# A change to a kernel

A Trainium2 kernel in raw Bass. Each change is traced through the code before it is run; then its result is given, and at the end why.

## The inputs

From the reference program:

~~~python
D_MODEL = 1024
BATCH = 1
SEQ = 256
DEPTH = 2
CTX_LEN = 256
GRID_W = 64
HEAD_DIM = 64
D_CONV = 256
CONV_W = 3
H_NA = 6
WIN_R_MAX = 8
WIN_C = 16
H_Q = 6
H_KV = 2
WINDOW = 128
BLK_Q = 128
ROPE_BASE = 10000.0
D_NA = H_NA * HEAD_DIM
D_SW = H_Q * HEAD_DIM
D_KV = H_KV * HEAD_DIM
D_MIX = D_CONV + D_NA + D_SW
N_BRANCH = 3
IN_COLS = 3 * D_CONV + 3 * D_NA + D_SW + 2 * D_KV + N_BRANCH * D_MODEL
N_GROUPS = 4
EXP_PER_GROUP = 8
N_EXPERTS = N_GROUPS * EXP_PER_GROUP
TOP_K = 2
D_EXPERT = 256
MOE_BLK = 256
EPS = 1e-6
NEG_INF = -1e30
kernel_name = "hybrid_conv_natten_swa_hmoe_dit"
_drawn_inputs = setup_inputs
def setup_inputs(seed: int = 0) -> dict:
    key = jax.random.key(seed)
    ks = jax.random.split(key, 26)
    f32 = jnp.float32
    def nrm(k, shape, scale):
        return jax.random.normal(k, shape, f32) * scale
    w_branch = jnp.concatenate([
        nrm(ks[12], (DEPTH, D_CONV, D_MODEL), D_CONV ** -0.5),
        nrm(ks[13], (DEPTH, D_NA, D_MODEL), D_NA ** -0.5),
        nrm(ks[14], (DEPTH, D_SW, D_MODEL), D_SW ** -0.5)], axis=1)
    return {
        "x": nrm(ks[0], (BATCH, SEQ, D_MODEL), 1.0),
        "c": nrm(ks[1], (BATCH, D_MODEL), 1.0),
        "ctx": nrm(ks[2], (BATCH, CTX_LEN, D_MODEL), 1.0),
        "c_ctx": nrm(ks[3], (D_MODEL,), 1.0),
        "w_mod": nrm(ks[4], (DEPTH, D_MODEL, 6 * D_MODEL), 0.5 * D_MODEL ** -0.5),
        "b_mod": nrm(ks[5], (DEPTH, 6 * D_MODEL), 0.02),
        "g_attn": 1.0 + nrm(ks[6], (DEPTH, D_MODEL), 0.05),
        "g_ffn": 1.0 + nrm(ks[7], (DEPTH, D_MODEL), 0.05),
        "w_in": nrm(ks[8], (DEPTH, D_MODEL, IN_COLS), D_MODEL ** -0.5),
        "conv_w": nrm(ks[9], (DEPTH, CONV_W, D_CONV), CONV_W ** -0.5),
        "rpb": nrm(ks[10], (DEPTH, H_NA, 2 * WIN_R_MAX - 1, 2 * WIN_C - 1), 0.1),
        "sinks": nrm(ks[11], (DEPTH, H_Q), 0.5),
        "w_branch": w_branch,
        "w_o": nrm(ks[15], (DEPTH, D_MODEL, D_MODEL), D_MODEL ** -0.5),
        "w_rg": nrm(ks[16], (DEPTH, D_MODEL, N_GROUPS), D_MODEL ** -0.5),
        "b_rg": nrm(ks[17], (DEPTH, N_GROUPS), 0.01),
        "w_re": nrm(ks[18], (DEPTH, D_MODEL, N_EXPERTS), D_MODEL ** -0.5),
        "b_re": nrm(ks[19], (DEPTH, N_EXPERTS), 0.01),
        "w_e_gate": nrm(ks[20], (DEPTH, N_EXPERTS, D_MODEL, D_EXPERT), D_MODEL ** -0.5),
        "w_e_up": nrm(ks[21], (DEPTH, N_EXPERTS, D_MODEL, D_EXPERT), D_MODEL ** -0.5),
        "w_e_down": nrm(ks[22], (DEPTH, N_EXPERTS, D_EXPERT, D_MODEL), D_EXPERT ** -0.5),
        "g_final": 1.0 + nrm(ks[23], (D_MODEL,), 0.05),
    }
def setup_inputs(seed=0):
    import zlib
    import numpy as np
    out = dict(_drawn_inputs(seed))
    spreads = {}
    factors = {'rpb': 23.741, 'sinks': 40.637, 'b_rg': 28.707, 'b_re': 7.946}
    for name, (base, spread) in spreads.items():
        noise = np.random.default_rng([zlib.crc32(name.encode()), seed]).standard_normal(out[name].shape)
        drawn = base * np.exp(spread * noise) if base else spread * noise
        out[name] = __import__('jax').numpy.asarray(drawn.astype(out[name].dtype))
    for name, factor in factors.items():
        out[name] = (out[name] * factor).astype(out[name].dtype)
    return out
~~~

## The kernel

This version passes the check below. Parts that the changes do not touch are left out, as marked.

~~~python
from contextlib import ExitStack
import numpy as np
import concourse.bass as bass
from concourse import mybir
P = 128
D = 1024
KD = D // P
SEQ, CTX, DEPTH = 256, 256, 2
NTOK = SEQ + CTX
GRID_W, HD, D_CONV, CONV_W = 64, 64, 256, 3
H_NA, WIN_R_MAX, WIN_C = 6, 8, 16
H_Q, H_KV, WINDOW = 6, 2, 128
D_NA, D_SW, D_KV = H_NA * HD, H_Q * HD, H_KV * HD
COL_NQ = 3 * D_CONV
COL_NV = COL_NQ + 2 * D_NA
COL_WQ = COL_NV + D_NA
COL_WK = COL_WQ + D_SW
COL_WV = COL_WK + D_KV
COL_G = COL_WV + D_KV
NG, EPG = 4, 8
NE = NG * EPG
NR = NG + NE
DE = 256
EPS = 1e-6
NEG = -1e30
ROPE_BASE = 10000.0
RPB_R, RPB_C = 2 * WIN_R_MAX - 1, 2 * WIN_C - 1
ROWS = SEQ // GRID_W
SCALE = HD ** -0.5
CW = 256
SLOTS = 6
UNROLL = 6
LOOPED = (NE - 8) // UNROLL
KU = 1
AHEAD = 4
CAP = 64
MAIN = NE * CAP
SPILL = [2 * NTOK // CAP, 2 * SEQ // CAP]
ROWS_D = MAIN + SPILL[0] * CAP
NBK = NTOK // CAP
# ... lines 41 to 44 left out
ALU = mybir.AluOpType
ACT = mybir.ActivationFunctionType
AX = mybir.AxisListType
CONST_COLS = dict(ident=P, upper=P, ones=P, rot=P, flip=P, cos=SEQ, sin=SEQ, mask_na=GRID_W,
                  mask_win=2 * SEQ, iota=NE, slot0=NE, thr=NBK - 1)
def constants():
# ... lines 51 to 76 left out
    c["iota"] = np.tile(np.arange(NE), (P, 1))
    c["slot0"] = np.tile(np.arange(NE) * CAP, (P, 1))
    c["thr"] = np.tile(np.arange(1, NBK) * CAP, (P, 1))
# ... lines 80 to 99 left out
PIECES = {("in", 7): 2, ("in", 8): 4, ("in", 9): 3}
def pieces(kind, index):
    if kind == "branch":
        return 3
    return PIECES.get((kind, index), 1)
STREAM = weight_stream()
AT = {key: j for j, key in enumerate(STREAM)}
LOADED = []
for _j, (_k, _l, _i) in enumerate(STREAM):
    LOADED.append((LOADED[_j - SLOTS] if _j >= SLOTS else 0) + 16 * pieces(_k, _i))
T_AH, T_AB, T_AC, T_NQ, T_WQ, T_NK, T_WK = 0, 2, 4, 6, 9, 12, 15
IN_TILES = {0: (0, 1), 1: (2, 3), 2: (4, 5), 3: (6, 7), 4: (8, 12), 5: (13, 14), 8: (9, 10), 9: (11, 15)}
def proj_outputs(l):
    out = [("bias", h, None) for h in range(H_NA)]
    for c in range(10):
        if c in IN_TILES:
            out += [("chan", c, t) for t in enumerate(IN_TILES[c])]
        else:
            out += [("val", c, tt) for tt in range(4)]
    return out
SPLIT = [(kind, l, c) for l in range(DEPTH) for kind, n in (("in", 10), ("gate", 12), ("wo", 4))
         for c in range(n)]
UNITS = KD // KU
UNIT0 = {key: UNITS * n for n, key in enumerate(SPLIT)}
OUTS = [proj_outputs(l) for l in range(DEPTH)]
N_OUT = len(OUTS[0])
def by_act(o):
    return OUTS[0][o][0] != "bias" and o % 2 == 0
N_ACT_OUT = sum(by_act(o) for o in range(N_OUT))
N_DVE_OUT = N_OUT - N_ACT_OUT
def out_count(l, o):
    mine = by_act(o)
    n = sum(by_act(q) == mine for q in range(o + 1))
    return mine, n + l * (N_ACT_OUT if mine else N_DVE_OUT)
def last_out(l, c):
    return l * N_OUT + 1 + max(o for o, x in enumerate(OUTS[l]) if x[0] != "bias" and x[1] == c)
def steps(l):
    out = [("na", h, False) for h in range(H_NA)] + [("win", h, False) for h in range(H_Q)]
    if l < DEPTH - 1:
        out += [("na", h, True) for h in range(H_NA)] + [("win", h, True) for h in range(H_Q)]
    return out
STEPS = [steps(l) for l in range(DEPTH)]
STEP0 = [0, len(STEPS[0])]
QT = [4, 2]
QN = [q * P for q in QT]
QT0 = [0, 4]
def lat_steps(l, s):
    return sum(not x[2] for k in range(l) for x in STEPS[k]) + sum(not x[2] for x in STEPS[l][:s + 1])
def width(l, s):
    family, _, on_ctx = STEPS[l][s]
    return (CTX if on_ctx else NTOK) + (family == "win")
SMALL = 16 * 6
def lin(i, first, per):
    return first if i is None else i * per + first
def program(nc, t, out):
    ctx = ExitStack()
    with ctx:
        def sb(name, shape, dt=F32):
            return ctx.enter_context(nc.sbuf_tensor(name, shape, dt))
        def sem(name):
            return ctx.enter_context(nc.semaphore(name))
        xd = nc.dram_tensor("dispatched", (ROWS_D, D), F32, kind="Internal").ap()
        yd = nc.dram_tensor("expert_rows", (ROWS_D, D), F32, kind="Internal").ap()
# ... lines 163 to 168 left out
        ring = sb("ring", [P, SLOTS, KD * CW])
        X = sb("X", [P, 4, D])
# ... lines 171 to 200 left out
        def tile(n, k=1):
            return arena[:, n:n + k, :].rearrange("p a b -> p (a b)")
# ... lines 203 to 219 left out
        S = [att[:, 1032 * b:1032 * b + 1032].rearrange("p (t c) -> p t c", t=2) for b in range(3)]
        PT = att[:, 3096:4120].rearrange("p (k q) -> p k q", k=4)
# ... lines 222 to 236 left out
        banks = ctx.enter_context(nc.psum_tensor("banks", [P, 8, 512], F32))
# ... lines 238 to 244 left out
        loaded = [sem(f"loaded{s}") for s in range(SLOTS)]
        cond_act = sem("cond_act")
        cond_ready = sem("cond_ready")
        mod_done = sem("mod_done")
# ... lines 249 to 259 left out
        w_lo_ready = sem("w_lo_ready")
# ... lines 261 to 283 left out
        gate_done = sem("gate_done")
        branch_done = sem("branch_done")
        sig_ready = sem("sig_ready")
        gated = sem("gated")
# ... lines 288 to 312 left out
        xeT_ready = sem("xeT_ready")
        e_gu_done = sem("e_gu_done")
        silu_ready = sem("silu_ready")
        hid_ready = sem("hid_ready")
        hid_turned = sem("hid_turned")
        hidT_ready = sem("hidT_ready")
        down_done = sem("down_done")
        y_out = sem("y_out")
        y_stored = [sem(f"y_stored{b}") for b in range(3)]
# ... lines 322 to 334 left out
        pool_seq = sem("pool_seq")
        def chunk(key):
            return ring[:, AT[key] % SLOTS, :].rearrange("p (k n) -> p k n", n=CW)
        def landed(eng, key, i=None):
            j = AT[key]
            eng.wait_ge(loaded[j % SLOTS], lin(i, LOADED[j], 16 * 3 * UNROLL // SLOTS))
        NORM_TILES = [[0, 1, 2, 3], [0, 1, 2, 3], [0, 1, 2, 3], [0, 1]]
        N0 = [0, 4, 8, 12, 14]
        MOD_BEFORE = [12, 20, 48, 48]
        E0 = [0, NE]
        ZEROED = 16 * (ROWS_D // P + (ROWS_D - MAIN) // P)
        def unit_read(u):
            kind, l, c = SPLIT[u // UNITS]
            if u % UNITS < UNITS - 1:
                return unit_done, (UNITS - 1) * (u // UNITS) + u % UNITS + 1
            if kind == "in":
                return proj_done, last_out(l, c)
            if kind == "gate":
                return gate_done, 24 * l + 2 * c + 2
            return wo_done, 4 * QT0[l] + QT[l] * (c + 1)
        def split_ahead(split, key, following):
            if key:
                for q in range(AHEAD, UNITS):
                    split(key, q)
            if following:
                for q in range(AHEAD):
                    split(following, q)
        X_BANK, H_BANK, GU_BANK, Y_BANK = (0, 6), (1, 7), (2, 3), (4, 5)
        def stores(n, b):
            return 32 * ((n - b + 2) // 3)
        def out_place(l, what, c, arg):
            if what == "val":
                return vals[:, arg, (c - 6) * CW:(c - 5) * CW], CW
            n = NTOK if arg[1] >= T_NK else QN[l]
            return arena[:, arg[1], 0:n], n
        block = ctx.enter_context(nc.Block())
        @block.sync
        def _(sp):
            def released(key, i=None):
                kind, l, c = key
                if kind == "mod":
                    return mod_done, 24 * l + c + 1
                if kind in ("in", "gate", "wo"):
                    return w_lo_ready, UNIT0[key] + UNITS
                if kind == "branch":
                    return branch_done, 24 * l + 6 * c + 6
                if kind in ("eg", "eu"):
                    return e_gu_done, lin(i, E0[l] + c + 1, UNROLL)
                return down_done, lin(i, E0[l] + c + 1, UNROLL)
            def load(j, i=None, e=None):
                kind, l, c = STREAM[j]
                dst = chunk(STREAM[j])
                if j >= SLOTS:
                    sp.wait_ge(*released(STREAM[j - SLOTS], i))
                done = loaded[j % SLOTS]
                if kind == "mod":
                    src = t["w_mod"][l].rearrange("(p k) n -> p k n", k=KD)[:, :, c * CW:(c + 1) * CW]
                    sp.dma_start(dst, src).then_inc(done, 16)
                elif kind in ("in", "gate"):
                    src = t["w_in"][l].rearrange("(p k) n -> p k n", k=KD)
                    if kind == "gate":
                        n, b = divmod(c, 3)
                        a = COL_G + b * D + n * CW
                        parts = [(0, a, CW)]
                    elif c <= 5:
                        parts = [(0, c * CW, CW)]
                    elif c == 6:
                        parts = [(0, COL_NV, CW)]
                    elif c == 7:
                        parts = [(0, COL_NV + CW, P), (P, COL_WV, P)]
                    else:
                        heads = [(0, 0), (0, 1), (1, 0), (1, 1)] if c == 8 else [(2, 0), (2, 1)]
                        parts = [(n * HD, COL_WQ + (g * 3 + tt) * HD, HD) for n, (tt, g) in enumerate(heads)]
                        if c == 9:
                            parts.append((P, COL_WK, P))
                    assert len(parts) == pieces(kind, c)
                    for to, fr, n in parts:
                        sp.dma_start(dst[:, :, to:to + n], src[:, :, fr:fr + n]).then_inc(done, 16)
                elif kind == "branch":
                    w = t["w_branch"][l][:, c * CW:(c + 1) * CW]
                    o2 = D_CONV + D_NA
                    sp.dma_start(dst[:, 0:5, :], w[0:o2].rearrange("(k p) n -> p k n", p=P)).then_inc(done, 16)
                    for g in range(2):
                        rows = w[o2 + g * 3 * HD:o2 + (g + 1) * 3 * HD]
                        sp.dma_start(dst[g * HD:(g + 1) * HD, 5:8, :],
                                     rows.rearrange("(t r) n -> r t n", r=HD)).then_inc(done, 16)
                elif kind == "wo":
                    src = t["w_o"][l].rearrange("(k p) n -> p k n", p=P)[:, :, c * CW:(c + 1) * CW]
                    sp.dma_start(dst, src).then_inc(done, 16)
                else:
                    name = {"eg": "w_e_gate", "eu": "w_e_up", "ed": "w_e_down"}[kind]
                    w = t[name][l, c] if e is None else t[name][l][bass.ds(e, 1)].rearrange("a r n -> (a r) n")
                    sp.dma_start(ring[:, j % SLOTS, :], w.rearrange("(p k) n -> p (k n)", p=P)).then_inc(done, 16)
            j = 0
            for l in range(DEPTH):
                first = AT[("eg", l, 4)]
                while j < first:
                    load(j)
                    j += 1
                with sp.Fori(0, LOOPED) as i:
                    for u in range(UNROLL):
                        e1, e0 = sp.snap(i * UNROLL + (4 + u)), sp.snap(i * UNROLL + (3 + u))
                        load(j, i, e1)
                        load(j + 1, i, e1)
                        load(j + 2, i, e0)
                        j += 3
                j = AT[("eg", l, NE - 4)]
                last = AT[("mod", 1, 13) if l == 0 else ("ed", l, NE - 1)]
                while j <= last:
                    load(j)
                    j += 1
                sp.wait_ge(meta_ready, l + 1)
                n_spill = sp.value_load(meta[0:1, 0:1], min_val=0, max_val=SPILL[l])
                with sp.If(n_spill > 0):
                    with sp.Fori(0, SPILL[l]) as b:
                        with sp.If(b < n_spill):
                            e = sp.value_load(meta[0:1, bass.ds(b + 1, 1)], min_val=0, max_val=NE - 1)
                            sp.wait_ge(spill_step[l], b * 9 + 1)
                            for dst, name in ((spill_gu[0], "w_e_gate"), (spill_gu[1], "w_e_up"),
                                              (spill_d, "w_e_down")):
                                w = t[name][l][bass.ds(e, 1)].rearrange("a r n -> (a r) n")
                                sp.dma_start(dst, w.rearrange("(p k) n -> p (k n)", p=P)).then_inc(spill_dma[l], 16)
            while j < len(STREAM):
                load(j)
                j += 1
        @block.gpsimd
        def _(pool):
            seq = [0]
            def link(ins):
                seq[0] += 1
                ins.then_inc(pool_seq, 1)
                pool.wait_ge(pool_seq, seq[0])
            def norm_tail(m):
                pool.wait_ge(shift_ready, m + 1)
                for tt in NORM_TILES[m][0::2]:
                    pool.wait_ge(h_scaled, N0[m] + tt + 1)
                    pool.tensor_tensor(htok[:, tt, :], htok[:, tt, :], mod_shift[tt // 2], ALU.add)\
                        .then_inc(h_even, 1)
            def zero_rows():
                zero = tile(T_AC, 2)
                pool.wait_ge(y_a_ready, 2)
                pool.memset(zero, 0.0).then_inc(zero_ready, 1)
                pool.wait_ge(zero_ready, 1)
                for dst, first in ((xd, 0), (yd, MAIN)):
                    for r in range(first // P, ROWS_D // P):
                        pool.dma_start(dst[r * P:(r + 1) * P, :], zero).then_inc(xd_zero, 16)
# ... lines 481 to 494 left out
            def merge(l):
                n = QN[l]
                pool.wait_ge(pv_done, STEP0[l] + len(STEPS[l]))
                for q in range(8):
                    pair, half = divmod(q, 2)
                    pool.wait_ge(gated, 24 * l + 6 * pair + 3 * half + 3)
                    s = [sig[2 * b + half][:, 0:n] for b in range(3)]
                    link(pool.tensor_tensor(mT[:, q, 0:n], s[0], s[1], ALU.add))
                    pool.tensor_tensor(mT[:, q, 0:n], mT[:, q, 0:n], s[2], ALU.add).then_inc(m_ready, 1)
            def residual(l):
                for c in range(4):
                    for tt in range(QT[l]):
                        r = c * QT[l] + tt
                        pool.wait_ge(upd_ready, 4 * QT0[l] + r + 1)
                        x = X[:, tt, c * CW:(c + 1) * CW]
                        pool.tensor_tensor(x, x, upd[r % 4], ALU.add).then_inc(x_attn, 1)
            def scatter(l):
                pool.wait_ge(slots_ready, l + 1)
                if l == 0:
                    pool.wait_ge(xd_zero, ZEROED)
                for tt in range(QT[l]):
                    for c in range(2):
                        pool.indirect_dma_start(
                            out=xd, out_offset=bass.IndirectOffsetOnAxis(ap=slots_u[:, c, tt:tt + 1], axis=0),
                            in_=htok[:, tt, :], in_offset=None).then_inc(scattered, 16)
            def combine(l):
                for b in range(3):
                    pool.wait_ge(y_stored[b], stores(E0[l] + NE, b))
                pool.wait_ge(rows_done, l + 1)
                for tt in range(QT[l]):
# ... lines 525 to 543 left out
        def _(pe):
            mm, turn = nc.tensor.matmul, nc.tensor.transpose
            def mod(l, c):
                if l == 0 and c == 0:
                    pe.wait_ge(cond_ready, 2)
                landed(pe, ("mod", l, c))
                m = 24 * l + c
                if m >= 4:
                    pe.wait_ge(mod_out, m - 3)
                w = chunk(("mod", l, c))
                for k in range(KD):
                    ins = mm(banks[:, 4 + (c + 2) % 4, 0:CW], cond_bc[:, k, :], w[:, k, :], start=k == 0, stop=k == KD - 1)
                ins.then_inc(mod_done, 1)
            def norm_turn(m):
                if m == 0:
                    pe.wait_ge(consts_in, 16)
                pe.wait_ge(mod_out, MOD_BEFORE[m])
                for n, tt in enumerate(NORM_TILES[m]):
                    pe.wait_ge(h_odd if tt % 2 else h_even, (N0[m] + n) // 2 + 1)
                    for half in range(2):
                        for q in range(4):
                            ins = turn(banks[:, 2 * n + half, q * P:(q + 1) * P], htok[:, tt, 4 * half + q::KD], ident)
                        ins.then_inc(h_turned, 1)
                pe.wait_ge(h_lo_ready, 2 * N0[m + 1])
            def split_units(key, outs, sides, done):
                for q in range(UNITS):
                    u = UNIT0[key] + q
                    pe.wait_ge(w_lo_ready, u + 1)
                    for out_ap, where in outs:
                        for kk in range(KU):
# ... lines 574 to 580 left out
            def chan_sides(n):
                def sides(buf, kk, k, half):
                    wh, wl = (w[:, buf, kk, half * P:(half + 1) * P] for w in (w_hi, w_lo))
                    return (wh, h_hi[:, k, 0:n]), (wh, h_lo[:, k, 0:n]), (wl, h_hi[:, k, 0:n])
                return sides
            def val_sides(buf, kk, k, tt):
                hh, hl = (h[:, k, tt * P:(tt + 1) * P] for h in (h_hi, h_lo))
                return (hh, w_hi[:, buf, kk, :]), (hl, w_hi[:, buf, kk, :]), (hh, w_lo[:, buf, kk, :])
            def project(l):
                def bank(o):
                    if o >= 8:
                        mine, count = out_count(l, o - 8)
                        pe.wait_ge(out_act if mine else out_dve, count)
                    return banks[:, o % 8, :]
# ... lines 595 to 610 left out
            def q_place(family, h):
                if family == "na":
                    return T_NQ + h // 2, HD * (h % 2)
                return T_WQ + h % 3, HD * (h // 3)
# ... lines 615 to 629 left out
            def turn_p(l, s):
                on_ctx = STEPS[l][s][2]
                g = STEP0[l] + s
                pe.wait_ge(p_ready, g + 1)
                if g:
                    pe.wait_ge(pt_dve, g)
                    pe.wait_ge(pt_act, g)
                for b in range(2):
                    for q in range(2 if on_ctx else 4):
                        ins = turn(banks[:, 4 + b, q * P:(q + 1) * P], S[s % 3][:, b, q * P:(q + 1) * P], ident)
                ins.then_inc(p_turned, 1)
# ... lines 641 to 653 left out
            def attention(l):
                n = len(STEPS[l])
                for s in range(-1, n + 2):
                    if s == 1:
                        pe.wait_ge(rope_done, 4 * (l + 1))
                    if s + 1 < n:
                        scores(l, s + 1)
                    if 0 <= s - 2 < n:
                        attend(l, s - 2)
                    if 0 <= s - 1 < n:
                        turn_p(l, s - 1)
            BRANCH = [(0, 1), (2, 3, 4), (5, 6, 7)]
            Y_TILE = [T_AH, T_AH + 1, T_NQ, T_NQ + 1, T_NQ + 2, T_WQ, T_WQ + 1, T_WQ + 2]
            def merge(l):
# ... lines 668 to 670 left out
                def bank(pair, r):
                    q = 12 * pair + r
                    if q >= 8:
                        pr, rr = divmod(q - 8, 12)
                        if rr < 6:
                            pe.wait_ge(sig_ready, 24 * l + 6 * pr + rr + 1)
                        else:
                            pe.wait_ge(gated, 24 * l + 6 * pr + rr - 6 + 1)
                    return banks[:, q % 8, 0:n]
                for pair in range(4):
# ... lines 681 to 685 left out
                    for half in range(2):
                        for b in range(3):
                            o = bank(pair, 6 + 3 * half + b)
                            for k in BRANCH[b]:
                                ins = mm(o, w[:, k, half * P:(half + 1) * P], arena[:, Y_TILE[k], 0:n],
                                         start=k == BRANCH[b][0], stop=k == BRANCH[b][-1])
                            ins.then_inc(branch_done, 1)
            def out_proj(l):
                pe.wait_ge(m_lo_ready, 8 * (l + 1))
                for c in range(4):
                    outs = []
                    for tt in range(QT[l]):
                        r = c * QT[l] + tt
                        if r >= 8:
                            pe.wait_ge(upd_ready, 4 * QT0[l] + r - 7)
                        outs.append((banks[:, r % 8, 0:CW], tt))
                    split_units(("wo", l, c), outs, val_sides, wo_done)
# ... lines 703 to 715 left out
            def ranks(l):
                pe.wait_ge(pick_ready, l + 1)
                for tt in range(QT[l]):
                    for u in range(tt + 1):
                        mm(banks[:, 1, tt * NE:(tt + 1) * NE], C["upper"] if u == tt else C["ones"], both[:, u, :],
                           start=u == 0, stop=u == tt)
                for u in range(QT[l]):
                    ins = mm(banks[:, 1, 4 * NE:5 * NE], C["ones"], both[:, u, :], start=u == 0, stop=u == QT[l] - 1)
                ins.then_inc(rank_done, 1)
            def hold():
                pe.nop().then_inc(pe_held, 1)
            def turn_x(b, f):
                for k in range(KD):
                    ins = turn(banks[:, X_BANK[f], k * CAP:(k + 1) * CAP], xe[b][:, k::KD], ident[0:CAP, 0:CAP])
                return ins
            def gate_up(b, f, wg, wu):
                for k in range(KD):
                    for half, w in enumerate((wg, wu)):
                        ins = mm(banks[half * CAP:(half + 1) * CAP, GU_BANK[f], 0:DE], xeT[b][:, k, :],
                                 w[:, k * DE:(k + 1) * DE], start=k == 0, stop=k == KD - 1)
                return ins
            def turn_hid(f):
                for k in range(2):
                    ins = turn(banks[:, H_BANK[f], k * CAP:(k + 1) * CAP], hid[f][:, k::2],
                               ident[CAP:2 * CAP, CAP:2 * CAP])
                return ins
            def down(f, w):
                for k in range(2):
                    for half in range(2):
                        ins = mm(banks[half * CAP:(half + 1) * CAP, Y_BANK[f], :], hidT[f][:, k, :],
                                 w[:, k * D + half * 512:k * D + half * 512 + 512], start=k == 0, stop=k == 1)
                return ins
            def slot_of(key):
                return ring[:, AT[key] % SLOTS, :]
            def step_x(l, e, i=None):
                n = E0[l] + e
                pe.wait_ge(xe_in[n % 3], lin(i, 16 * (n // 3 + 1), 16 * UNROLL // 3))
                if n >= 2:
                    pe.wait_ge(xeT_ready, lin(i, n - 1, UNROLL))
                hold()
                turn_x(n % 3, n % 2).then_inc(xe_turned, 1)
            def step_gu(l, e, i=None):
                n = E0[l] + e
                landed(pe, ("eg", l, e), i)
                landed(pe, ("eu", l, e), i)
                if n >= 2:
                    pe.wait_ge(hid_ready, lin(i, n - 1, UNROLL))
                pe.wait_ge(xeT_ready, lin(i, n + 1, UNROLL))
                gate_up(n % 3, n % 2, slot_of(("eg", l, e)), slot_of(("eu", l, e))).then_inc(e_gu_done, 1)
            def step_h(l, e, i=None):
                n = E0[l] + e
                if n >= 2:
                    pe.wait_ge(hidT_ready, lin(i, n - 1, UNROLL))
                pe.wait_ge(hid_ready, lin(i, n + 1, UNROLL))
                hold()
                turn_hid(n % 2).then_inc(hid_turned, 1)
            def step_d(l, e, i=None):
                n = E0[l] + e
                landed(pe, ("ed", l, e), i)
                if n >= 2:
                    pe.wait_ge(y_out, lin(i, n - 1, UNROLL))
                pe.wait_ge(hidT_ready, lin(i, n + 1, UNROLL))
                down(n % 2, slot_of(("ed", l, e))).then_inc(down_done, 1)
            def expert_step(l, e, i=None):
                step_h(l, e, i)
                if e + 2 < NE:
                    step_x(l, e + 2, i)
                if e + 1 < NE:
                    step_gu(l, e + 1, i)
                step_d(l, e, i)
            def experts(l):
                pe.wait_ge(mod_out, 36 if l == 0 else 48)
                step_x(l, 0)
                step_x(l, 1)
                step_gu(l, 0)
                for e in range(3):
                    expert_step(l, e)
                with pe.Fori(0, LOOPED) as i:
                    for e in range(3, 3 + UNROLL):
                        expert_step(l, e, i)
                for e in range(NE - 5, NE):
                    expert_step(l, e)
            def spill(l):
                pe.wait_ge(meta_ready, l + 1)
                pe.wait_ge(y_out, E0[l] + NE)
                n_spill = pe.value_load(meta[0:1, 0:1], min_val=0, max_val=SPILL[l])
                with pe.If(n_spill > 0):
# ... lines 803 to 848 left out
        def _(act):
            seq = [0]
            fn = nc.scalar.activation
            def link(ins):
                seq[0] += 1
                ins.then_inc(act_seq, 1)
                act.wait_ge(act_seq, seq[0])
            def small_loads(l):
                for dst, src in (
                    (sinks_bc[:, :], t["sinks"][l].partition_broadcast(P)),
                    (convw[:, :, :], t["conv_w"][l].rearrange("(c p) j -> p c j", p=P)),
                    (w_router[:, :, 0:NG], t["w_rg"][l].rearrange("(p k) n -> p k n", k=KD)),
                    (w_router[:, :, NG:NR], t["w_re"][l].rearrange("(p k) n -> p k n", k=KD)),
                    (b_router[:, 0:NG], t["b_rg"][l].partition_broadcast(P)),
                    (b_router[:, NG:NR], t["b_re"][l].partition_broadcast(P)),
                ):
                    act.dma_start(dst, src).then_inc(small_in[l], 16)
            def load_g(m):
                src = [t["g_attn"][0], t["g_ffn"][0], t["g_attn"][1], t["g_ffn"][1], t["g_final"]][m]
                act.dma_start(g_bc, src.partition_broadcast(P)).then_inc(g_in, 16)
            def load_rev(l, heads=range(H_NA)):
                for r in range(2):
                    for h in heads:
                        off = ((l * H_NA + h) * RPB_R + 5 - r) * RPB_C - 48
                        src = bass.AP(t["rpb"].tensor, off, [[1, GRID_W], [RPB_C, 6], [1, GRID_W]])
                        dst = rev[r * GRID_W:(r + 1) * GRID_W, h * 384:(h + 1) * 384]
                        act.dma_start(dst.rearrange("p (j c) -> p j c", j=6), src).then_inc(rev_in, 16)
            act.dma_start(cond[:, 0, :], t["c"][0].rearrange("(p k) -> p k", k=KD)).then_inc(cond_in, 16)
            act.dma_start(cond[:, 1, :], t["c_ctx"].rearrange("(p k) -> p k", k=KD)).then_inc(cond_in, 16)
            def load_bias(l, sec):
                act.dma_start(modc[:, sec, :], t["b_mod"][l][sec * D:(sec + 1) * D].partition_broadcast(P))\
                   .then_inc(bias_in[sec % 3], 16)
            load_bias(0, 0)
            act.wait_ge(cond_in, 32)
            fn(cond_s[:, :, :], cond[:, :, :], ACT.Silu).then_inc(cond_act, 1)
            act.wait_ge(mod_done, 1)
            load_bias(0, 1)
            act.wait_ge(mod_done, 2)
            act.dma_start(X[:, 0:2, :], t["x"][0].rearrange("(t p) d -> p t d", p=P)).then_inc(x_in, 16)
            act.wait_ge(mod_done, 4)
            act.dma_start(X[:, 2:4, :], t["ctx"][0].rearrange("(t p) d -> p t d", p=P)).then_inc(x_in, 16)
            load_g(0)
            act.wait_ge(mod_done, 6)
            load_bias(0, 2)
            act.dma_start(consts[:, :], t["consts"]).then_inc(consts_in, 16)
            small_loads(0)
            load_rev(0)
            def spread(dst, section, s):
                for half in range(2):
                    ins = fn(dst[64 * half:64 * half + 64, :], modc[64 * s:64 * s + 64, section, :], ACT.Copy)
                return ins
            def root_table():
                fn(stat[:, 16:17], ident[:, 0:1], ACT.Sqrt)
            def streams(m):
                return 1 if m == 3 else 2
            def norm(m):
                l, ffn = divmod(m, 2)
                if m >= 1:
                    act.wait_ge(scale_ready, m)
                    if ffn:
                        act.wait_ge(branch_done, 24 * (l + 1))
                        load_g(m)
                    root_table()
# ... lines 912 to 931 left out
                if ffn:
                    act.wait_ge(small_in[l], SMALL)
                    act.wait_ge(*unit_read(UNIT0[("wo", l, 3)] + UNITS - 1))
                    fn(r_hi, w_router[:, :, :], ACT.Copy).then_inc(router_hi_ready, 1)
                for n, tt in enumerate(NORM_TILES[m]):
                    for half in range(2):
                        act.wait_ge(h_turned, 2 * (N0[m] + n) + half + 1)
                        fn(h_hi[:, 4 * half:4 * half + 4, tt * P:(tt + 1) * P],
                           banks[:, 2 * n + half, :].rearrange("p (k s) -> p k s", k=4), ACT.Copy).then_inc(h_hi_ready, 1)
            def split_w(key, q):
                u = UNIT0[key] + q
                if q == 0:
                    landed(act, key)
                if u >= AHEAD:
                    act.wait_ge(*unit_read(u - AHEAD))
                fn(w_hi[:, u % AHEAD, :, :], chunk(key)[:, q * KU:(q + 1) * KU, :], ACT.Copy).then_inc(w_hi_ready, 1)
            def project(l):
                split_ahead(split_w, None, ("in", l, 0))
                for ch in range(10):
                    split_ahead(split_w, ("in", l, ch), ("in", l, ch + 1) if ch < 9 else ("gate", l, 0))
                    for o, (what, c, arg) in enumerate(OUTS[l]):
                        if by_act(o) and c == ch:
                            act.wait_ge(proj_done, l * N_OUT + o + 1)
                            dst, n = out_place(l, what, c, arg)
                            fn(dst, banks[:, o % 8, 0:n], ACT.Copy).then_inc(out_act, 1)
# ... lines 957 to 990 left out
            def gates(l):
                n = QN[l]
                for pair in range(4):
                    for r in range(6):
                        g = 3 * pair + r // 2
                        if r % 2 == 0:
                            split_ahead(split_w, ("gate", l, g), ("gate", l, g + 1) if g < 11 else ("wo", l, 0))
                        act.wait_ge(gate_done, 24 * l + 6 * pair + r + 1)
                        if pair:
# ... lines 1000 to 1012 left out
                        load_bias(0, sec)
            def out_proj(l):
                for c in range(4):
                    split_ahead(split_w, ("wo", l, c), ("wo", l, c + 1) if c < 3 else None)
            def route(l):
                nt = QT[l]
                act.wait_ge(lgT_done, l + 1)
                fn(lgT[:, 0:QN[l]], banks[0:NR, 2, 0:QN[l]], ACT.Copy).then_inc(lgT_out, 1)
                if l == 0:
                    act.wait_ge(gate_ready, 1)
                    for sec in range(3):
                        load_bias(1, sec)
                for r, (dst, src) in enumerate((
                    (prod[:, 0, 0:nt, 0:8], prod[:, 0, 0:nt, 0:8]),
                    (rt[:, 16:16 + nt], rt[:, 12:12 + nt]),
                )):
                    act.wait_ge(router_exp_in, 2 * l + r + 1)
                    fn(dst, src, ACT.Exp).then_inc(router_exp, 1)
            def silu(l, e, i=None):
                n = E0[l] + e
                if n >= 2:
                    act.wait_ge(hid_ready, lin(i, n - 1, UNROLL))
                act.wait_ge(e_gu_done, lin(i, n + 1, UNROLL))
                fn(act_g[n % 2], banks[0:CAP, GU_BANK[n % 2], 0:DE], ACT.Silu).then_inc(silu_ready, 1)
            def store_y(l, e, i=None):
                n = E0[l] + e
                row = e * CAP if i is None else act.snap(i * (UNROLL * CAP) + e * CAP)
                row2 = (e + 5) * CAP if i is None else act.snap(i * (UNROLL * CAP) + (e + 5) * CAP)
                b = n % 3
                if n >= 3:
                    act.wait_ge(y_stored[b], lin(i, stores(n, b), 32 * UNROLL // 3))
                act.wait_ge(down_done, lin(i, n + 1, UNROLL))
                fn(y_sb[b], banks[:, Y_BANK[n % 2], :], ACT.Copy).then_inc(y_out, 1)
                act.wait_ge(y_out, lin(i, n + 1, UNROLL))
                for half in range(2):
                    act.dma_start(yd[bass.ds(row, CAP), half * 512:(half + 1) * 512],
                                  y_sb[b][half * CAP:(half + 1) * CAP, :]).then_inc(y_stored[b], 16)
                if e + 5 < NE:
                    act.wait_ge(xe_turned, lin(i, n + 3, UNROLL))
                    act.dma_start(xe[(n + 5) % 3], xd[bass.ds(row2, CAP), :]).then_inc(xe_in[(n + 5) % 3], 16)
            def experts(l):
                act.wait_ge(xd_zero, ZEROED)
                act.wait_ge(scattered, 32 * (QT0[l] + QT[l]))
                for e in range(5 - 2):
                    n = E0[l] + e
                    act.dma_start(xe[n % 3], xd[e * CAP:(e + 1) * CAP, :]).then_inc(xe_in[n % 3], 16)
                act.wait_ge(mod_out, 24 * (l + 1))
                for s in range(2 - l):
                    ins = spread(gate_f[s], 5, s)
                ins.then_inc(gate_f_ready, 1)
                if l == 0:
                    small_loads(1)
                for e in (3, 4):
                    n = E0[l] + e
                    act.wait_ge(xe_turned, n - 2)
                    act.dma_start(xe[n % 3], xd[e * CAP:(e + 1) * CAP, :]).then_inc(xe_in[n % 3], 16)
                silu(l, 0)
                for e in range(3):
                    silu(l, e + 1)
                    store_y(l, e)
                with act.Fori(0, LOOPED) as i:
                    for e in range(3, 3 + UNROLL):
                        silu(l, e + 1, i)
                        store_y(l, e, i)
                for e in range(NE - 5, NE):
                    if e + 1 < NE:
                        silu(l, e + 1)
                    if e == NE - 1:
                        act.wait_ge(scale_ready, 2 * (l + 1))
                        act.wait_ge(xe_turned, E0[l] + NE)
                        load_g(2 * (l + 1))
                    store_y(l, e)
                    if l == 0 and e < 30:
                        if e == 27:
                            act.wait_ge(gate_f_ready, 1)
                            act.wait_ge(mod_out, 36)
                            act.wait_ge(s_dve, lat_steps(0, len(STEPS[0]) - 1))
                        load_bias(1, e - 24)
                        load_rev(1, range(2 * (e - 27), 2 * (e - 27) + 2))
            def spill(l):
                act.wait_ge(meta_ready, l + 1)
                for b in range(3):
                    act.wait_ge(y_stored[b], stores(E0[l] + NE, b))
                n_spill = act.value_load(meta[0:1, 0:1], min_val=0, max_val=SPILL[l])
                step = spill_step[l]
                with act.If(n_spill > 0):
                    act.wait_ge(xe_turned, E0[l] + NE)
                    act.nop().then_inc(step, 1)
                    act.nop().then_inc(spill_out[l], 32)
                    with act.Fori(0, SPILL[l]) as b:
                        with act.If(b < n_spill):
                            row = act.snap(b * CAP + MAIN)
                            act.wait_ge(step, b * 9 + 1)
                            act.dma_start(xe[0], xd[bass.ds(row, CAP), :]).then_inc(spill_dma[l], 16)
                            act.wait_ge(step, b * 9 + 4)
                            fn(act_g[0], banks[0:CAP, GU_BANK[0], 0:DE], ACT.Silu).then_inc(step, 1)
# ... lines 1109 to 1112 left out
                            for half in range(2):
                                act.dma_start(yd[bass.ds(row, CAP), half * 512:(half + 1) * 512],
                                              y_sb[0][half * CAP:(half + 1) * CAP, :]).then_inc(spill_out[l], 16)
                    act.wait_ge(spill_out[l], n_spill * 32 + 32)
                    act.nop().then_inc(step, 1)
                act.nop().then_inc(rows_done, 1)
            def weigh(l, tt):
                act.wait_ge(got_in[tt], 32 * (l + 1))
                if tt == 0:
                    act.wait_ge(wts_ready, l + 1)
                fn(got[tt][1], got[tt][1], ACT.Copy, scale=wts[:, 1, tt:tt + 1]).then_inc(y_weighted, 1)
# ... lines 1124 to 1146 left out
        def _(dve):
            v = nc.vector
            seq = [0]
            def link(ins):
                seq[0] += 1
                ins.then_inc(dve_seq, 1)
                dve.wait_ge(dve_seq, seq[0])
# ... lines 1154 to 1157 left out
            def mod_add(l, c):
                m = 24 * l + c
                sec, q = divmod(c, 4)
                if q == 0:
                    dve.wait_ge(bias_in[sec % 3], 16 * (2 * l + c // 12 + 1))
                dve.wait_ge(mod_done, m + 1)
                dst = modc[:, sec, q * CW:(q + 1) * CW]
                v.tensor_tensor(dst, banks[:, 4 + (c + 2) % 4, 0:CW], dst, ALU.add).then_inc(mod_out, 1)
            def rstd(m, tiles):
                dve.wait_ge(sq_done, N0[m] + len(tiles))
                v.tensor_scalar(stat[:, 4:8], stat[:, 0:4], 1.0 / D, EPS, ALU.mult, ALU.add).then_inc(ms_ready, 1)
                dve.wait_ge(std_ready, m + 1)
                link(v.reciprocal(stat[:, 12:16], stat[:, 8:12]))
            def scales(m):
# ... lines 1172 to 1178 left out
                if ffn:
                    dve.wait_ge(xd_zero, ZEROED)
                    dve.wait_ge(branch_done, 24 * (l + 1))
                    dve.wait_ge(upd_ready, 4 * (QT0[l] + QT[l]))
                for s in range(1 if m == 3 else 2):
                    for half in range(2):
                        link(v.tensor_copy(mod_scale[s][64 * half:64 * half + 64, :], modc[64 * s:64 * s + 64, sec, :]))
            def norm(m):
# ... lines 1187 to 1199 left out
                for n, tt in enumerate(NORM_TILES[m]):
                    for half in range(2):
                        dve.wait_ge(h_hi_ready, 2 * (N0[m] + n) + half + 1)
                        place = slice(4 * half, 4 * half + 4), slice(tt * P, (tt + 1) * P)
                        v.tensor_tensor(h_lo[:, place[0], place[1]],
                                        banks[:, 2 * n + half, :].rearrange("p (k s) -> p k s", k=4),
                                        h_hi[:, place[0], place[1]].bitcast(F32), ALU.subtract).then_inc(h_lo_ready, 1)
            def split_w(key, q):
                u = UNIT0[key] + q
                dve.wait_ge(w_hi_ready, u + 1)
                v.tensor_tensor(w_lo[:, u % AHEAD, :, :], chunk(key)[:, q * KU:(q + 1) * KU, :],
                                w_hi[:, u % AHEAD, :, :].bitcast(F32), ALU.subtract).then_inc(w_lo_ready, 1)
            def project(l):
                split_ahead(split_w, None, ("in", l, 0))
# ... lines 1214 to 1284 left out
            def gates(l):
                n = QN[l]
                def merged_lo(q):
                    dve.wait_ge(m_hi_ready, 8 * l + q + 1)
                    v.tensor_tensor(h_lo[:, q, 0:n], mT[:, q, 0:n], h_hi[:, q, 0:n].bitcast(F32), ALU.subtract)\
                        .then_inc(m_lo_ready, 1)
                for pair in range(4):
                    for g in range(3 * pair, 3 * pair + 3):
                        split_ahead(split_w, ("gate", l, g), ("gate", l, g + 1) if g < 11 else ("wo", l, 0))
                    for half in range(2):
                        for b in range(3):
                            dve.wait_ge(branch_done, 24 * l + 6 * pair + 3 * half + b + 1)
                            dve.wait_ge(sig_ready, 24 * l + 6 * pair + 2 * b + half + 1)
                            s = sig[2 * b + half][:, 0:n]
# ... lines 1299 to 1304 left out
            def residual(l):
                dve.wait_ge(gate_ready, l + 1)
                for c in range(4):
                    split_ahead(split_w, ("wo", l, c), ("wo", l, c + 1) if c < 3 else None)
                    for tt in range(QT[l]):
                        r = c * QT[l] + tt
                        dve.wait_ge(wo_done, 4 * QT0[l] + r + 1)
                        if r >= 4:
                            dve.wait_ge(x_attn, 4 * QT0[l] + r - 3)
                        v.tensor_tensor(upd[r % 4], banks[:, r % 8, 0:CW], gate_bc[tt // 2][:, c * CW:(c + 1) * CW],
                                        ALU.mult).then_inc(upd_ready, 1)
# ... lines 1316 to 1356 left out
            def weights(l):
                nt = QT[l]
                dve.wait_ge(router_exp, 2 * l + 2)
                link(v.tensor_reduce(rt[:, 4:4 + nt], prod[:, 0, 0:nt, 0:8], AX.X, ALU.add))
                link(v.tensor_scalar(rt[:, 20:20 + nt], rt[:, 16:16 + nt], 1.0, None, ALU.add))
                link(v.tensor_tensor(rt[:, 24:24 + nt], rt[:, 20:20 + nt], rt[:, 4:4 + nt], ALU.mult))
                link(v.reciprocal(wts[:, 0, 0:nt], rt[:, 24:24 + nt]))
                v.tensor_tensor(wts[:, 1, 0:nt], wts[:, 0, 0:nt], rt[:, 16:16 + nt], ALU.mult).then_inc(wts_ready, 1)
            def place(l):
                nt = QT[l]
                def picked(dst, table):
                    link(v.tensor_tensor(prod[:, 0, 0:nt, :], pick[:, 0, 0:nt, :], table, ALU.mult))
                    link(v.tensor_tensor(prod[:, 1, 0:nt, :], pick[:, 1, 0:nt, :], table, ALU.mult))
                    link(v.tensor_reduce(dst, prod[:, :, 0:nt, :], AX.X, ALU.add))
                def small(n):
                    return rt[:, n:n + 2 * nt].rearrange("p (c t) -> p c t", c=2)
# ... lines 1373 to 1408 left out
            def take_xT(l, e, i=None):
                n = E0[l] + e
                if n >= 3:
                    dve.wait_ge(e_gu_done, lin(i, n - 2, UNROLL))
                dve.wait_ge(xe_turned, lin(i, n + 1, UNROLL))
                v.tensor_copy(xeT[n % 3], banks[:, X_BANK[n % 2], :].rearrange("p (k s) -> p k s", k=KD))\
                    .then_inc(xeT_ready, 1)
            def take_hid(l, e, i=None):
                n = E0[l] + e
                if n >= 2:
                    dve.wait_ge(hid_turned, lin(i, n - 1, UNROLL))
                dve.wait_ge(silu_ready, lin(i, n + 1, UNROLL))
                v.tensor_tensor(hid[n % 2], act_g[n % 2], banks[CAP:2 * CAP, GU_BANK[n % 2], 0:DE], ALU.mult)\
                    .then_inc(hid_ready, 1)
            def take_hidT(l, e, i=None):
                n = E0[l] + e
                if n >= 2:
                    dve.wait_ge(down_done, lin(i, n - 1, UNROLL))
                dve.wait_ge(hid_turned, lin(i, n + 1, UNROLL))
                v.tensor_copy(hidT[n % 2][:, :, :], banks[:, H_BANK[n % 2], 0:2 * CAP].rearrange("p (k s) -> p k s", k=2))\
                    .then_inc(hidT_ready, 1)
            def expert_step(l, e, i=None):
                take_hidT(l, e, i)
                if e + 2 < NE:
                    take_xT(l, e + 2, i)
                if e + 1 < NE:
                    take_hid(l, e + 1, i)
            def experts(l):
                take_xT(l, 0)
                take_xT(l, 1)
                take_hid(l, 0)
                for e in range(3):
                    expert_step(l, e)
                with dve.Fori(0, LOOPED) as i:
                    for e in range(3, 3 + UNROLL):
                        expert_step(l, e, i)
                for e in range(NE - 5, NE):
                    expert_step(l, e)
# ... lines 1447 to 1461 left out
            def combine(l):
                between = [(14, 17), (17, 18), (18, 20), ()] if l == 0 else [()] * 2
                dve.wait_ge(gate_f_ready, l + 1)
                dve.wait_ge(wts_ready, l + 1)
                for tt in range(QT[l]):
                    for c in range(*between[tt]) if between[tt] else ():
                        mod_add(1, c)
                    y0, y1 = got[tt]
                    dve.wait_ge(y_weighted, QT0[l] + tt + 1)
                    link(v.scalar_tensor_tensor(y0, y0, wts[:, 0, tt:tt + 1], y1, ALU.mult, ALU.add))
                    v.tensor_tensor(y0, y0, gate_f[tt // 2], ALU.mult).then_inc(y_gated, 1)
# ... lines 1473 to 1519 left out
INPUTS = ["x", "c", "ctx", "c_ctx", "w_mod", "b_mod", "g_attn", "g_ffn", "w_in", "conv_w", "rpb", "sinks",
          "w_branch", "w_o", "w_rg", "b_rg", "w_re", "b_re", "w_e_gate", "w_e_up", "w_e_down", "g_final"]
def kernel(**inputs):
# ... lines 1523 to 1529 left out
    for name, a in given.items():
        arrays[f"in_{name}"] = a
        t[name] = nc.dram_tensor(f"in_{name}", a.shape, mybir.dt.from_np(a.dtype), kind="ExternalInput").ap()
    out = nc.dram_tensor("out", (1, SEQ, D), F32, kind="ExternalOutput").ap()
# ... lines 1534 to 1536 left out
~~~

## The check

Each version is built for the chip and then run in the instruction-level simulator with its race detector on. The run must end, and the outputs must be finite and agree with the reference within bounds. A version can fail by a data race, a semaphore race, a deadlock, NaN or inf, wrong values, a read of memory that it has not written, or a refusal by the build. The simulator fills memory that was never written with NaN and refuses most reads of bytes that still belong to an earlier tile.

## Change 1, to the kernel above

~~~diff
--- before.py
+++ after.py
@@ -367,22 +367,24 @@
                 return vals[:, arg, (c - 6) * CW:(c - 5) * CW], CW
             n = NTOK if arg[1] >= T_NK else QN[l]
             return arena[:, arg[1], 0:n], n
+        def released(key, i=None):
+            kind, l, c = key
+            if kind == "mod":
+                return mod_done, 24 * l + c + 1
+            if kind in ("in", "gate", "wo"):
+                return w_lo_ready, UNIT0[key] + UNITS
+            if kind == "branch":
+                return branch_done, 24 * l + 6 * c + 6
+            if kind in ("eg", "eu"):
+                return e_gu_done, lin(i, E0[l] + c + 1, UNROLL)
+            return down_done, lin(i, E0[l] + c + 1, UNROLL)
         block = ctx.enter_context(nc.Block())
         @block.sync
         def _(sp):
-            def released(key, i=None):
-                kind, l, c = key
-                if kind == "mod":
-                    return mod_done, 24 * l + c + 1
-                if kind in ("in", "gate", "wo"):
-                    return w_lo_ready, UNIT0[key] + UNITS
-                if kind == "branch":
-                    return branch_done, 24 * l + 6 * c + 6
-                if kind in ("eg", "eu"):
-                    return e_gu_done, lin(i, E0[l] + c + 1, UNROLL)
-                return down_done, lin(i, E0[l] + c + 1, UNROLL)
             def load(j, i=None, e=None):
                 kind, l, c = STREAM[j]
+                if kind == "ed":
+                    return
                 dst = chunk(STREAM[j])
                 if j >= SLOTS:
                     sp.wait_ge(*released(STREAM[j - SLOTS], i))
@@ -422,7 +424,7 @@
                     src = t["w_o"][l].rearrange("(k p) n -> p k n", p=P)[:, :, c * CW:(c + 1) * CW]
                     sp.dma_start(dst, src).then_inc(done, 16)
                 else:
-                    name = {"eg": "w_e_gate", "eu": "w_e_up", "ed": "w_e_down"}[kind]
+                    name = {"eg": "w_e_gate", "eu": "w_e_up"}[kind]
                     w = t[name][l, c] if e is None else t[name][l][bass.ds(e, 1)].rearrange("a r n -> (a r) n")
                     sp.dma_start(ring[:, j % SLOTS, :], w.rearrange("(p k) n -> p (k n)", p=P)).then_inc(done, 16)
             j = 0
@@ -433,10 +435,9 @@
                     j += 1
                 with sp.Fori(0, LOOPED) as i:
                     for u in range(UNROLL):
-                        e1, e0 = sp.snap(i * UNROLL + (4 + u)), sp.snap(i * UNROLL + (3 + u))
+                        e1 = sp.snap(i * UNROLL + (4 + u))
                         load(j, i, e1)
                         load(j + 1, i, e1)
-                        load(j + 2, i, e0)
                         j += 3
                 j = AT[("eg", l, NE - 4)]
                 last = AT[("mod", 1, 13) if l == 0 else ("ed", l, NE - 1)]
@@ -1034,6 +1035,12 @@
                     act.wait_ge(hid_ready, lin(i, n - 1, UNROLL))
                 act.wait_ge(e_gu_done, lin(i, n + 1, UNROLL))
                 fn(act_g[n % 2], banks[0:CAP, GU_BANK[n % 2], 0:DE], ACT.Silu).then_inc(silu_ready, 1)
+            def load_d(l, e, i=None):
+                j = AT[("ed", l, e)]
+                act.wait_ge(*released(STREAM[j - SLOTS], i))
+                w = t["w_e_down"][l, e] if i is None else \
+                    t["w_e_down"][l][bass.ds(act.snap(i * UNROLL + e), 1)].rearrange("a r n -> (a r) n")
+                act.dma_start(ring[:, j % SLOTS, :], w.rearrange("(p k) n -> p (k n)", p=P)).then_inc(loaded[j % SLOTS], 16)
             def store_y(l, e, i=None):
                 n = E0[l] + e
                 row = e * CAP if i is None else act.snap(i * (UNROLL * CAP) + e * CAP)
@@ -1043,6 +1050,8 @@
                     act.wait_ge(y_stored[b], lin(i, stores(n, b), 32 * UNROLL // 3))
                 act.wait_ge(down_done, lin(i, n + 1, UNROLL))
                 fn(y_sb[b], banks[:, Y_BANK[n % 2], :], ACT.Copy).then_inc(y_out, 1)
+                if e + 2 < NE:
+                    load_d(l, e + 2, i)
                 act.wait_ge(y_out, lin(i, n + 1, UNROLL))
                 for half in range(2):
                     act.dma_start(yd[bass.ds(row, CAP), half * 512:(half + 1) * 512],
@@ -1051,6 +1060,8 @@
                     act.wait_ge(xe_turned, lin(i, n + 3, UNROLL))
                     act.dma_start(xe[(n + 5) % 3], xd[bass.ds(row2, CAP), :]).then_inc(xe_in[(n + 5) % 3], 16)
             def experts(l):
+                for e in range(2):
+                    load_d(l, e)
                 act.wait_ge(xd_zero, ZEROED)
                 act.wait_ge(scattered, 32 * (QT0[l] + QT[l]))
                 for e in range(5 - 2):
~~~

### Trace

1. Hunks in diff order.
- `released` moves out of the `sync` block to program level, with the same returns.
- `load(j)` on SP returns at once when `kind == "ed"`. This drops a wait, a DMA into `ring` and an increment of `loaded[j % SLOTS]`.
- The name table of the last branch loses `"ed"`.
- The SP `Fori` loses `e0` and `load(j + 2, i, e0)`; `j += 3` stays.
- ACT gains `load_d(l, e, i)`: a wait on `released(STREAM[j - SLOTS], i)`, then a DMA of `w_e_down` into `ring[:, j % SLOTS, :]` that adds 16 to `loaded[j % SLOTS]`.
- `store_y` gains `load_d(l, e + 2, i)` after the copy into `y_sb`.
- `experts` on ACT gains `load_d(l, 0)` and `load_d(l, 1)` as its first instructions.

2. The move of `released`. It reads `mod_done`, `w_lo_ready`, `branch_done`, `e_gu_done`, `down_done`, `UNIT0`, `UNITS`, `UNROLL`, `E0` and `lin`. All are program-level or module-level names, set before the blocks are traced. Both callers find it. Closed.

3. Stream order around the experts. `weight_stream` is left out, but printed lines constrain it. In the SP loop, from `j = AT[("eg", l, 4)]`, the loads were `e1, e1, e0`, so the order there is eg4, eu4, ed3, eg5, eu5, ed4. The loop's release is `released(STREAM[j - SLOTS], i)`, with steps of `UNROLL` only for expert kinds. For the formula to be right at i = 1, the six entries before eg4 must be eg2, eu2, ed1, eg3, eu3, ed2. The PE takes chunks as gu(0), gu(1), d(0), gu(2), d(1). The stream that fits is eg0, eu0, eg1, eu1, ed0, eg2, eu2, ed1, eg3, eu3, ed2. With eg0 at a, ed0 is at a+4, ed1 at a+7 and ed2 at a+10.

4. Slots and releases in steady state. `load_d(l, e + 2)` targets the slot of ed(e), since the two are six entries apart. The wait is `down_done` at E0+e+1, which `store_y` has already taken as n+1. At e = 3, i = 0, l = 0: key ed5, predecessor ed3, value 4, and `store_y` waited for 4. At e = 8, i = 3: the wait is 3·6+9 = 27, the index is 18+10 = 28 and the expert stored is 26. This is consistent.

5. Coverage. The start loads 0 and 1. The stores 0, 1, 2 load 2, 3, 4. The loop has `LOOPED` = 24/6 = 4 trips of six and loads 5 to 28. The last stores 27, 28, 29 load 29, 30, 31, and stores 30 and 31 load none because of `if e + 2 < NE`. Each down matrix is loaded into `ring` once. The stream advances 18 entries per trip, a multiple of 6, so the static slot number holds.

6. Is `loaded[s]` still ordered when SP and ACT both feed it? ed(e) and ed(e+2) share a slot and both come from ACT. The second is issued after `down_done` for the first, which the PE gives only after `landed(pe, ("ed", l, e), i)` saw the full count. At a border with an SP load, the later load waits on the release of the earlier chunk, which also follows its landing. The Trainium skill's page on DMA says two DMAs in flight on one semaphore can fill each other's count; here one has landed before the next is issued. Closed.

7. The prologue on ACT. Is every wait of `load_d(l, 0)` and `load_d(l, 1)` reachable before ACT does more? For ed0 the predecessor is a-2, before eg0. Its kind depends on the omitted stream, so its wait is not settled here. For ed1 at a+7 the predecessor is a+1, which is eu0. `released` then gives `e_gu_done, lin(None, E0[l] + 0 + 1, UNROLL)`, that is 1 for l = 0 and 33 for l = 1.

8. Who raises `e_gu_done` to 1? Only `gate_up(...).then_inc(e_gu_done, 1)` in `step_gu(0, 0)` on the PE. Before it, `experts` on the PE runs `step_x(l, 0)`, which has `pe.wait_ge(xe_in[n % 3], ...)` at 16 for n = 0. `step_gu` also waits for `xeT_ready` at 1, which DVE gives after `xe_turned`, raised by that same `step_x`.

9. Who raises `xe_in[0]`? The lines are `act.dma_start(xe[n % 3], xd[e * CAP:(e + 1) * CAP, :]).then_inc(xe_in[n % 3], 16)` in ACT's `experts`, and the one in `store_y`. Both follow `load_d(l, 1)` in ACT's program. For l = 0 nothing earlier raised it. So ACT waits for `e_gu_done` ≥ 1, the PE for `xe_in[0]` ≥ 16, and the increment stands behind ACT's wait. The ring of waits closes.

10. Could another order of the first chunks break it? Step 3 leaves the order of the five entries before eg2 inferred from the PE's use. If those five are eg0, eu0, eg1, eu1, ed0 in any order, a+1 is one of them. An eg or eu of expert 0 or 1 asks for `e_gu_done` of 1 or 2, and ed0 asks for `down_done` of 1. All need the PE to pass `step_x(0, 0)`. The PE's expert steps use no `mod` chunk, and SP's `last` places `mod` 13 of layer 1 at the end of that stretch, so no such chunk is expected between. The stall therefore does not depend on that order.

11. Is the SP loading of ed1 in the earlier code subject to the same wait? It was, but on SP's queue, which carries no token rows. There the wait only held back weights, while ACT went on to the `xe` loads. Moving the wait to ACT's head is what joins the two.

12. Remaining places. The new DMA is issued from ACT, SBUF destination and DRAM source, no cast, so it is legal. `act.snap(i * UNROLL + e)` with e up to 10 and i up to 3 gives at most 28, in bounds. SP's skipped `ed` entries leave its later waits on `down_done` intact for whatever chunk follows in those slots. `got`, `spill` and `combine` are partly left out and hold no line that could free ACT here.

13. Weighing. The steady part of the move is sound in slots, counts and coverage. The one fault is the second prologue load, which waits for expert 0's gate and up product before ACT fetches expert 0's rows. It holds on every schedule, in layer 0 already, and no wrong byte is reached before it. The forecast is that ACT and PE stop for ever.

Verdict before the run: it deadlocks (chance of passing: 3 in 100).

### Result

The version deadlocked.

~~~text
DeadlockException: Deadlock detected!
simulate(): machine quiescent with 12 timeline(s) still parked — deadlock:
  Core 0: ACT waits for PE, PE waits for ACT.
  The program has branches, so an instruction said to be still to come may never run.
  Core 0: ACT is stuck at I-8369 (DMACopy, kernel.py:1043): e_gu_done (Sem186) is 0 and must be >= 1. PE I-3806 (Matmult, kernel.py:735) would add 1, but comes 34 instructions after I-3769, where PE is stuck; 27 more instructions would add to it.
  Core 0: PE is stuck at I-3769 (EventSemaphore, just before kernel.py:730): xe_in0 (Sem181) is 0 and must be >= 16. ACT I-8372 (DMACopy, kernel.py:1069) would add 16, but comes 2 instructions after I-8369, where ACT is stuck; 9 more instructions would add to it.
  Core 0: PL is stuck at I-776 (EventSemaphore, just before kernel.py:527): y_stored0 (Sem193) is 0 and must be >= 352. ACT I-8399 (D
~~~

## Trying a fix

Step 9 found this ring: ACT I-8369 is the DMA of `load_d(0, 1)`, held for `e_gu_done` (Sem186) at 1, and PE I-3769 is `step_x(0, 0)`, held for `xe_in0` at 16. The repair must issue ed1 after the `xe` loads; the cut PL line only follows.

~~~diff
--- before.py
+++ after.py
@@ -1061,6 +1061,5 @@
                     act.dma_start(xe[(n + 5) % 3], xd[bass.ds(row2, CAP), :]).then_inc(xe_in[(n + 5) % 3], 16)
             def experts(l):
-                for e in range(2):
-                    load_d(l, e)
+                load_d(l, 0)
                 act.wait_ge(xd_zero, ZEROED)
                 act.wait_ge(scattered, 32 * (QT0[l] + QT[l]))
@@ -1079,4 +1078,5 @@
                     act.dma_start(xe[n % 3], xd[e * CAP:(e + 1) * CAP, :]).then_inc(xe_in[n % 3], 16)
                 silu(l, 0)
+                load_d(l, 1)
                 for e in range(3):
                     silu(l, e + 1)
~~~

`silu(l, 0)` already waits for `e_gu_done` at `E0[l] + 1`, so ed1 then adds no new wait. The PE needs ed1 only in `step_d(l, 1)`, and ed0 stays in front for `step_d(l, 0)`. ACT issues 2 + 3 + 24 + 3 = 32 down loads per layer. The remaining risk is the left-out predecessor of ed0 in layer 1, or a fault that the early stall hid; neither looks likely. Chance of passing: 88 in 100.

The patched version passed the check.

The run confirms that the program ends with right values in both layers; it was not made on a chip. The patch cures the fault and keeps every down load into `ring` on ACT. "The repair must issue ed1 after the `xe` loads" is too wide: before `step_gu(l, 0)` the PE needs only the rows of experts 0 and 1. The chosen place gives up issuing ed1 before `silu(l, 0)`. The printed code shows no other place to mend.

## Why change 1 failed

The rule comes from the code: an engine cannot raise a semaphore from behind its own wait. These are real semaphore waits, and the Trainium skill's page on debugging hangs lists unsatisfiable waits as a cause, so a chip would hang too (not run). Before the change the wait stood on SP's queue, which does not issue the `xe` loads.

The trace in hindsight. The forecast was right, and steps 7 to 9 decided it. Steps 3 and 10 inferred the chunk order, because `weight_stream` is left out. The result confirms what mattered: the predecessor of ed1 waits on `e_gu_done`. It also settles step 7's doubt about ed0: ACT got past `load_d(l, 0)` in layer 0, and the patched version, which leaves that call at the head, passed with layer 1 included. The steady-state counts of steps 4 and 5 recount correctly (27, 28, 26), and the patched version keeps them. Step 6 is too general where it says that ed(e) and ed(e+2) share a slot. In the order of step 3, if ed31 comes directly after ed30, ed31 takes the slot of eg30, which SP loaded, and not that of ed29. The wait is then on `e_gu_done`, which follows the landing of eg30, so step 6's conclusion stays.

To carry over. When a load moves to another engine's queue, look up the wait it carries and check that the engine raising that semaphore needs nothing, up to that increment, that the new queue issues after the wait. Do this separately for the prologue, where the slot's previous chunk may belong to the work not yet started.
